# Transformer layer: two gated feed-forward blocks around gated linear attention

A Trainium2 kernel in Tile, and a series of changes to it. Each change is traced through the code, then its result is given.

The kernel runs one layer on a 1024 by 1024 input: a gated feed-forward block, a mixer of gated linear-attention heads, and a second feed-forward block, with layer norms between them. The operands of the feed-forward products are split into a high and a low `F32R` part, and `proj` and `down` sum three TensorE products per block in PSUM, `proj` two where `lo` is `None`. `ffn_pairs` takes two hidden blocks at a time and replaces eight block products by the seven in `PRODUCTS`, of which P6, P5, P7 and P3 take as token operands the sums that `token_sums` leaves in `self.sx`. SBUF tiles come from tags with a fixed number of slots, and `stage()` walks through the 4 `gs`, 4 `sn` and 9 `ev` slots as one ring of 17 indices. No semaphore is written by hand: the framework orders instructions by their reads and writes of tiles, and a new tile waits until a slot of its tag is released by the last access of an older one.

## The inputs

The reference program's inputs, by name, type and shape:

~~~text
x: float32 [1, 1024, 1024]
ffn1_w_gate: float32 [1, 1024, 2816]
ffn1_w_up: float32 [1, 1024, 2816]
ffn1_w_down: float32 [1, 2816, 1024]
ln1_g: float32 [1, 1024]
ln1_b: float32 [1, 1024]
w_in: float32 [1, 1024, 3608]
conv_w: float32 [1, 4, 1536]
a_log: float32 [1, 4]
dt_bias: float32 [1, 4]
gdn_norm_w: float32 [1, 128]
w_gk: float32 [1, 16, 256]
b_gk: float32 [1, 256]
gla_norm_w: float32 [1, 128]
w_out: float32 [1, 1024, 1024]
ln2_g: float32 [1, 1024]
ln2_b: float32 [1, 1024]
ffn2_w_gate: float32 [1, 1024, 2816]
ffn2_w_up: float32 [1, 1024, 2816]
ffn2_w_down: float32 [1, 2816, 1024]
ln3_g: float32 [1, 1024]
ln3_b: float32 [1, 1024]
~~~

## The kernel

This version passes the check below. Parts that the changes do not touch are left out, as marked.

~~~python
from contextlib import ExitStack
import numpy as np
import concourse.bass as bass
import concourse.bacc as bacc
import concourse.tile as tile
from concourse import mybir
from concourse.bass_utils import run_bass_kernel_spmd as _run
F32 = mybir.dt.float32
F32R = mybir.dt.float32r
U8 = mybir.dt.uint8
AF = mybir.ActivationFunctionType
ALU = mybir.AluOpType
AX = mybir.AxisListType.X
PSUM = bass.MemoryType.PSUM
P = 128
D = 1024
S = 1024
KB = 8
DFF = 2816
NF = DFF // P
HT = 512
NC = 4
HALVES = [slice(0, HT), slice(HT, D)]
ALPHA = 2.0 ** 0.25
LN_EPS = 1e-5 / ALPHA ** 2
RMS_EPS = 1e-6
BIG = 1.0e4
NH = 4
B0 = 16
LEVELS = (16,)
GLEVELS = (64, 32, 16, 8, 4, 2, 1)
C_ID, C_TRI, C_ONE, C_MP, C_MN, C_BD, C_E8 = 0, 128, 256, 384, 512, 640, 768
C_SEL = 768 + B0
C_END = C_SEL + 2
MASKW = P // 2 * len(GLEVELS)
BANKS = {"pa": 2, "pd": 3, "pm": 3}
BUFS = {"w": 6, "h": 3, "xf": 3, "wr": 7, "f": 4, "g": 6, "gs": 4, "sn": 4, "ev": 9, "raw": 1, "q": 1, "k": 2, "v": 1, "tt": 1, "z": 1, "on": 2, "am": 1, "pt": 1, "qd": 1, "vb": 1,
        "v0": 1, "v1": 1, "kd": 1, "mi": 1, "ui": 1, "wi": 2}
K1, K2 = 12, 8
PRODUCTS = (("P1", 0), ("P2", 1), ("P6", 0), ("P5", 1), ("P7", 0), ("P4", 0), ("P3", 1))
TURNS = "ggdgdgdgdgdgdudududduddudduu"
DEEP = 4
LAST = 4
AHEAD = 1
ORDER = (('L', 0), ('G', 0), ('G', 1), ('G', 2), ('G', 3), ('L', 1))
X0 = 6
EXTRA = ((12, 12, 24, 12, 48, 60), (0, 0, 0, 12, 72, 48))
PG = ((6, 11, 20, 26, 4, 4, 5, 7, 3, 6, 5, 1, 5), (9, 11, 20, 26, 6, 3, 4, 9, 3, 6, 3, 1, 6), (9, 11, 20, 26, 6, 4, 4, 7, 4, 6, 3, 1, 6), (9, 11, 20, 18, 6, 3, 2, 11, 3, 6, 6, 1, 6), (15, 11, 20, 26, 5, 4, 4, 7, 3, 6, 3, 1, 6), (8, 8, 20, 26, 6, 6, 4, 7, 4, 6, 3, 1, 6), (9, 11, 20, 26, 6, 1, 4, 9, 3, 5, 2, 1, 6), (9, 6, 20, 26, 6, 4, 2, 7, 3, 6, 3, 1, 6))
PL = ((10, 13, 5, 8, 5, 4), (13, 15, 5, 21, 5, 4), (10, 15, 5, 9, 4, 4), (23, 15, 5, 8, 5, 4))
PN = (42, 2, 27, 0)
# ... lines 51 to 64 left out
def masks():
    p = np.arange(P)[:, None]
    f = np.arange(P)[None, :]
    out = []
    for b in GLEVELS:
        i = np.arange(P).reshape(-1, 2, b)[:, 1, :].reshape(-1)[None, :]
        out.append((p // (2 * b) == i // (2 * b)) & (p % (2 * b) < b))
    return np.concatenate(out, axis=1).astype(np.float32)
class Layer:
    def __init__(self, tc, ctx, a):
        self.tc, self.nc, self.a = tc, tc.nc, a
        pool = lambda name, bufs, **kw: ctx.enter_context(tc.tile_pool(name=name, bufs=bufs, **kw))
        self.cp = pool("cp", 1)
        self.xp = pool("xp", 1)
        self.wp = pool("wp", 1)
        self.sl = pool("sl", 1)
        self.dp = pool("dp", 1, space=bass.MemoryType.DRAM)
# ... lines 82 to 88 left out
        self.accd = [self.dp.tile([P, D], F32, name=f"accd{c}", tag=f"accd{c}", bufs=1) for c in range(KB)]
        self.raw, self.sx = {}, {}
        self.x2d = {}
    def nm(self, s):
        self.n += 1
        return f"{s}_{self.n}"
    def bank(self, tag):
        return self.ps.tile([P, HT], F32, name=self.nm(tag), tag=tag, bufs=BANKS[tag])
    def wt(self, pool, shape, tag, bufs, dt=F32):
        return pool.tile([P] + shape, dt, name=self.nm(tag), tag=tag, bufs=bufs)
    def u(self, tag, pool=None):
        return self.wt(pool or self.mp, [HT], tag, BUFS[tag])
    def tiny(self, tag, w=NC):
        return self.wt(self.sp, [w], tag, 2)
    def phase(self, name, side=None):
        return self.tc.tile_pool(name=self.nm(name), bufs=1, reuse_waits="tile")
    def stage(self):
        self.staged = (self.staged + 1) % sum(BUFS[t] for t in ("gs", "sn", "ev"))
        n = self.staged
        for t in ("gs", "sn", "ev"):
            if n < BUFS[t]:
                return self.u(t, self.fx)
            n -= BUFS[t]
    def xtile(self, half, k):
        for x, t in ((self.xh, "xh"), (self.xl, "xl")):
            x[half][k] = self.wt(self.xp, [HT], f"{t}{half}{k}", 1, F32R)
        return self.xh[half][k], self.xl[half][k]
    def split(self, hi, lo, src):
        self.nc.scalar.copy(hi, src)
        self.nc.vector.tensor_tensor(lo, src, hi.bitcast(F32), ALU.subtract)
    def weight(self, src, pool=None, tag="w"):
        out = []
        for sl in HALVES:
            raw = self.u("wr", self.wp)
            self.nc.sync.dma_start(raw[:], src[:, sl])
            hi, lo = [self.wt(pool or self.wp, [HT], tag + t, BUFS[tag], F32R) for t in "hl"]
            self.split(hi[:], lo[:], raw[:])
            out.append((hi, lo))
        return out
    def constants(self, cp):
        nc = self.nc
        self.cst = cp.tile([P, C_END], F32, name="cst")
        self.ident = self.cst[:, C_ID:C_ID + P]
        self.lncol = cp.tile([P, 48], F32, name="lncol")
        self.msk = cp.tile([P, MASKW], U8, name="msk")
        self.small = cp.tile([P, 52], F32, name="small")
        self.rowb = cp.tile([P, 8], F32, name="rowb")
        self.wgk = cp.tile([P, 2 * P], F32, name="wgk")
    def load_constants(self):
        nc, a = self.nc, self.a
        nc.sync.dma_start(self.cst[:], a["cst"])
        nc.sync.dma_start(self.lncol[:], a["lncol"])
        for j in range(0, MASKW, HT):
            w = min(HT, MASKW - j)
            raw = self.u("wr", self.wp)
            nc.sync.dma_start(raw[:, 0:w], a["msk"][:, j:j + w])
            nc.scalar.copy(self.msk[:, j:j + w], raw[:, 0:w])
        nc.sync.dma_start(self.small[:], a["small"])
        nc.sync.dma_start(self.rowb[:], a["row"].partition_broadcast(P))
        nc.sync.dma_start(self.wgk[:], a["wgk"])
        nc.vector.tensor_scalar(self.small[:, 0:50], self.small[:, 0:50], 0.5, None, ALU.mult)
        nc.scalar.activation(self.rowb[:, 4:8], self.rowb[:, 4:8], AF.Exp)
    def load_x(self, half, k):
        h, l = self.xtile(half, k)
        raw = self.raw[half, k] = self.stage()
        self.nc.sync.dma_start(raw[:], self.a["xT"][half, k])
        self.split(h[:], l[:], raw[:])
        if half and k >= KB // 2:
            q = k - KB // 2
            self.token_sums(q, {(i, j): self.raw[i, 4 * j + q] for i in range(2) for j in range(2)})
    def spill(self, c, src):
        self.nc.sync.dma_start(self.accd[c][:], src)
    def load_acc(self, pool):
        for c in range(KB):
            self.acc[c] = self.wt(pool, [D], f"acc{c}", 1)
            self.nc.sync.dma_start(self.acc[c][:], self.accd[c][:])
    def add_out(self, t, c, d):
        self.nc.gpsimd.dma_start(self.accd[c][:, HALVES[d]], t[:], accum_op=ALU.add)
    def proj(self, w, half):
        nc = self.nc
        ps = self.bank("pa")
        xh, xl = self.xh[half], self.xl[half]
        for k in range(KB):
            yield 3
            hi, lo = w[k // 4]
            sl = slice(k % 4 * P, (k % 4 + 1) * P)
            nc.tensor.matmul(ps[:], hi[:, sl], xh[k][:], start=(k == 0), stop=False)
            nc.tensor.matmul(ps[:], hi[:, sl], xl[k][:], start=False, stop=(lo is None and k == KB - 1))
            if lo is not None:
                nc.tensor.matmul(ps[:], lo[:, sl], xh[k][:], start=False, stop=(k == KB - 1))
        return ps
    def down(self, hs, ws, half, scale, cs=range(4), sums=None, cuts=((0, HT), (HT, D)), ahead=1, out=False):
        nc = self.nc
        n = len(hs)
        units = [(c, d, cut) for d, cut in enumerate(cuts) for c in cs]
        while units:
            now, units = units[:ahead], units[ahead:]
            ahead = 1
            yield 3 * n * len(now)
            ps = [self.bank("pd")[:, 0:cut[1] - cut[0]] for c, d, cut in now]
            for part in (range(n - 1), range(n - 1, n)) if len(now) > 1 else (range(n),):
                for p, (c, d, cut) in zip(ps, now):
                    sl, ds = slice(c * P, (c + 1) * P), slice(cut[0] % HT, (cut[1] - 1) % HT + 1)
                    for i in part:
                        (hh, hl), (wh, wl) = hs[i], ws[i][cut[0] // HT]
                        nc.tensor.matmul(p, hh[:, sl], wh[:, ds], start=(i == 0), stop=False)
                        nc.tensor.matmul(p, hh[:, sl], wl[:, ds], start=False, stop=False)
                        nc.tensor.matmul(p, hl[:, sl], wh[:, ds], start=False, stop=(i == n - 1))
            for p, (c, d, cut) in zip(ps, now):
                if out == "first":
                    t = self.u("ev", self.fx)
                    nc.sync.dma_start(t[:], self.a["x"][4 * half + c][:, slice(*cut)])
                    nc.vector.scalar_tensor_tensor(t[:], p, scale / ALPHA, t[:], ALU.mult, ALU.add)
                    nc.sync.dma_start(self.accd[4 * half + c][:, slice(*cut)], t[:])
                    continue
                if out:
                    t = self.u("ev", self.fx)
                    nc.scalar.activation(t[:], p, AF.Copy, scale=scale / ALPHA)
                    self.add_out(t, 4 * half + c, d)
                    continue
                acc = self.acc[4 * half + c][:, slice(*cut)]
                nc.vector.scalar_tensor_tensor(acc, p, scale / ALPHA, acc, ALU.mult, ALU.add,
                                               accum_out=None if sums is None else sums[:, d:d + 1])
    def ln_norm(self, c):
        acc = self.acc[c]
        mv = self.ln_stats(c)
        self.nc.vector.tensor_scalar(acc[:], acc[:], mv[:, 0:1], mv[:, 3:4], ALU.subtract, ALU.mult)
    def ln_stats(self, c, cuts=2):
        nc = self.nc
        acc = self.acc[c]
        st = self.wt(self.sl, [4, 6], "st", 2)
        mv = self.wt(self.sl, [4], "mv", 3)
        w = D // cuts
        for j in range(cuts):
            nc.vector.bn_stats(st[:, j, :], acc[:, j * w:(j + 1) * w])
        nc.vector.bn_aggr(mv[:, 0:2], st[:, 0:cuts])
        nc.vector.tensor_scalar(mv[:, 2:3], mv[:, 1:2], LN_EPS, None, ALU.add)
        nc.gpsimd.tensor_tensor(mv[:, 3:4], mv[:, 2:3], self.mhalf[:, 0:1], ALU.pow)
        return mv
    def ln_row(self, i, d, tags="gb", bufs=1):
        out = []
        for j in range(2):
            t = self.wt(self.hp, [HT], tags[j], bufs)
            self.nc.sync.dma_start(t[:], self.a["lnrow"][2 * i + j, d * HT:(d + 1) * HT].partition_broadcast(P))
            out.append(t)
        return out
    def ln(self, i, half):
# ... lines 236 to 240 left out
        for k in range(KB):
# ... lines 242 to 249 left out
            if i:
                x = self.x2d[half, k] = self.dp.tile([P, HT], F32, name=self.nm("x2d"), tag=f"x2d{half}{k}", bufs=1)
                nc.sync.dma_start(x[:], xf[:])
            self.split(h[:], l[:], xf[:])
    def ln_rows(self, i, half):
        nc = self.nc
        cs = range(4 * half, 4 * half + 4)
        for d in range(2):
            g, b = self.ln_row(i, d)
            for c in cs:
                acc = self.acc[c][:, d * HT:(d + 1) * HT]
                nc.vector.tensor_tensor(acc, acc, g[:], ALU.mult)
                nc.vector.tensor_tensor(acc, acc, b[:], ALU.add)
    def out_stats(self, c, sums):
        nc = self.nc
        if not c:
            self.rows = [self.ln_row(2, 0), self.ln_row(2, 1, ("hh", "hl"), BUFS["h"])]
        if sums is None:
            mv = self.ln_stats(c, 4)
        else:
            mv, sq = self.wt(self.sl, [4], "mv", 3), self.wt(self.sl, [2], "sq", 2)
            nc.vector.tensor_scalar(mv[:, 0:1], sums[:, 0:1], sums[:, 1:2], 1.0 / D, ALU.add, ALU.mult)
# ... lines 272 to 280 left out
    def centre(self, c, mv, ds=(0, 1)):
        for d in ds:
            t = self.centred[c, d] = self.u("xf", self.hp)
            self.nc.vector.scalar_tensor_tensor(t[:], self.acc[c][:, HALVES[d]], mv[:, 0:1], self.rows[d][0][:],
                                                ALU.subtract, ALU.mult)
    def out_rows(self, c):
        nc = self.nc
        mv = self.mv[c]
        for d, ds in enumerate(HALVES):
            acc = self.acc[c][:, ds]
            if (c, d) not in self.centred:
                self.centre(c, mv, (d,))
            nc.vector.scalar_tensor_tensor(acc, self.centred[c, d][:], mv[:, 3:4], self.rows[d][1][:], ALU.mult, ALU.add)
            if c == KB - 1:
                nc.sync.dma_start(self.a["out"][c][:, ds], acc)
        if c < KB - 1:
            nc.sync.dma_start(self.a["out"][c], self.acc[c][:])
    def gate_silu(self, w, half, tanh):
        nc = self.nc
        ps = yield from self.proj(w, half)
        s = self.u(*self.scr)
        if tanh:
            nc.scalar.activation(s[:], ps[:], AF.Tanh, scale=0.5)
            nc.vector.scalar_tensor_tensor(s[:], s[:], 1.0, ps[:], ALU.add, ALU.mult)
        else:
            nc.scalar.activation(s[:], ps[:], AF.Silu)
        return s
    def up(self, w, half, s, pool, tags, bufs):
        ps = yield from self.proj(w, half)
        self.nc.vector.tensor_tensor(s[:], s[:], ps[:], ALU.mult)
        hs = [self.wt(pool, [HT], t, bufs, F32R) for t in tags]
        self.split(hs[0][:], hs[1][:], s[:])
        return hs
    def hidden(self, idx, f, halves, pool, tags, bufs, tanh=False):
        wgu = self.a[f"gu{idx}"]
        wg = self.weight(wgu[f, 0])
        ss, hs = {}, {}
        for half in halves:
            ss[half] = yield from self.gate_silu(wg, half, tanh)
        wu = self.weight(wgu[f, 1])
        for half in halves:
            hs[half] = yield from self.up(wu, half, ss[half], pool, tags, bufs)
        return hs
    def hidden_first(self, pool, tags, bufs):
        wgu = self.a["gu1"]
        wg = [[self.wt(self.wp, [HT], "w" + t, BUFS["w"], F32R) for t in "hl"] for _ in range(2)]
        cuts = (0, P, HT, D)
        for i in range(3):
            sl = slice(cuts[i], cuts[i + 1])
            raw = self.u("wr", self.wp)[:, 0:cuts[i + 1] - cuts[i]]
            self.nc.sync.dma_start(raw, wgu[0, 0][:, sl])
            self.split(*[t[:, cuts[i] % HT:(cuts[i + 1] - 1) % HT + 1] for t in wg[i // 2]], raw)
            self.load_x(0, i)
        for k in range(3, KB):
            self.load_x(0, k)
        wu = self.weight(wgu[0, 1])
        for k in range(KB):
            self.load_x(1, k // 2 + k % 2 * KB // 2)
        hs = {}
        for half in range(2):
            s = now(self.gate_silu(wg, half, False))
            hs[half] = now(self.up(wu, half, s, pool, tags, bufs))
        return hs
    def ffn(self, idx, fs, half, out=False):
        pool, tags, n = (self.fx, ("gh", "gl"), 4) if out else (self.hp, ("hh", "hl"), BUFS["h"])
        for i in range(0, len(fs), 2):
            hs = []
            for f in fs[i:i + 2]:
                h = yield from self.hidden(idx, f, (half,), pool, tags, n, not out)
                hs.append(h[half])
            ws = [self.weight(self.a[f"wd{idx}"][f]) for f in fs[i:i + 2]]
            yield from self.down(hs, ws, half, 0.5 if out else 0.25, ahead=AHEAD, out=out)
    def first_pair(self):
        hs = [self.hidden_first(self.fx, ("gh", "gl"), 4), now(self.hidden(1, 1, (0, 1), self.fx, ("gh", "gl"), 4))]
        ws = [self.weight(self.a["wd1"][f]) for f in range(2)]
        for half in range(2):
            now(self.down([h[half] for h in hs], ws, half, 0.5, out="first"))
    def last_blocks(self, fs):
        with self.phase("ep") as fx:
            self.hp = fx
            self.scr = "xf", fx
            self.load_acc(fx)
            for k in range(KB // 2):
                self.restore(1, k)
            for half in range(2):
                hs = [now(self.hidden(2, f, (half,), fx, ("gh", "gl"), BUFS["g"])) for f in fs]
                self.last_downs(fs, hs, half, fx)
    def last_downs(self, fs, hs, half, fx):
        ws = [self.weight(self.a["wd2"][f], *((fx, "f") if 2 * n < BUFS["f"] else ())) for n, f in enumerate(fs)]
        for c in range(4):
            sums = self.wt(self.sl, [2], "sums", 2) if c < 3 else None
            last = half == 1 and c == 3
            work = self.down([h[half] for h in hs], ws, half, 0.5, [c], sums,
                             ((0, HT), (HT, HT + HT // 2), (HT + HT // 2, D)) if last else ((0, HT), (HT, D)))
            for _ in range(2):
                next(work)
            if half or c:
                self.out_rows(4 * half + c - 1)
            now(work)
            self.out_stats(4 * half + c, sums)
        if half:
            self.out_rows(KB - 1)
    def restore(self, half, k):
        src = self.a["xT"][half, k] if not self.x2d else self.x2d[half, k][:]
        h, l = self.xtile(half, k)
        raw = self.u("wr", self.wp)
        self.nc.sync.dma_start(raw[:], src)
        self.split(h[:], l[:], raw[:])
    def token_sums(self, q, a):
        tt = self.nc.vector.tensor_tensor
        s1, s2 = self.stage(), self.stage()
        tt(s1[:], a[1, 0][:], a[1, 1][:], ALU.add)
        tt(s2[:], s1[:], a[0, 0][:], ALU.subtract)
        tt(a[0, 0][:], a[0, 0][:], a[1, 0][:], ALU.subtract)
        tt(a[0, 1][:], a[0, 1][:], s2[:], ALU.subtract)
        for n, t in (("P6", s2), ("P5", s1), ("P7", a[0, 0]), ("P3", a[0, 1])):
            hl = [self.wt(self.fs, [HT], f"s{n}{q}{e}", 1, F32R) for e in "hl"]
            self.split(hl[0][:], hl[1][:], t[:])
            self.sx[n, q] = hl
    def token_sums_of(self, q):
        a = {}
        for i, j in ((1, 0), (1, 1), (0, 0), (0, 1)):
            a[i, j] = self.stage()
            self.nc.sync.dma_start(a[i, j][:], self.x2d[i, 4 * j + q][:])
        self.token_sums(q, a)
    def tokens(self, n):
        x = lambda half, j: [(self.xh[half][k], self.xl[half][k]) for k in range(4 * j, 4 * j + 4)]
        return {"P1": lambda: x(0, 0), "P2": lambda: x(0, 1), "P4": lambda: x(1, 1)}.get(n, lambda: [self.sx[n, q] for q in range(4)])()
    def weight_sums(self, order, b11, b12, b21, b22):
        tt = self.nc.vector.tensor_tensor
        def load(src):
            t = self.u("wr", self.wp)
            self.nc.sync.dma_start(t[:], src)
            return t
        def parts(t):
            hl = [self.wt(self.wp, [HT], "w" + e, BUFS["w"], F32R) for e in "hl"]
            self.split(hl[0][:], hl[1][:], t[:])
            return hl
        t11, t21 = load(b11), load(b21)
        yield parts(t11)
        t12, t22 = load(b12), load(b22)
        yield parts(t21)
        t2 = self.u("wr", self.wp)
        tt(t11[:], t12[:], t11[:], ALU.subtract)
        tt(t2[:], t22[:], t11[:], ALU.subtract)
        yield parts(t2)
        yield parts(t11)
        for n in order:
            if n == "P3":
                yield parts(t22)
            elif n == "P4":
                tt(t21[:], t21[:], t2[:], ALU.subtract)
                yield parts(t21)
            else:
                tt(t12[:], t22[:], t12[:], ALU.subtract)
                yield parts(t12)
    def project(self, ops, hid, up):
        nc = self.nc
        tt, copy = nc.vector.tensor_tensor, nc.scalar.copy
        banks, kept = [], {}
        def keep(n, bank):
            kept[n] = self.u("sn", self.fx)
            copy(kept[n][:], bank[:])
        def done(n, w):
            if not up:
                g = self.u("gs", self.fx)
                if w is None:
                    nc.scalar.activation(g[:], banks[0][:], AF.Silu)
                else:
                    t, bank = w
                    tt(g[:], t[:], bank[:], ALU.add)
# ... lines 452 to 455 left out
            if w is None:
                tt(g[:], g[:], banks[0][:], ALU.mult)
            else:
                t, bank = w
                tt(t[:], t[:], bank[:], ALU.add)
# ... lines 461 to 463 left out
        for n, b in PRODUCTS:
            yield
            op = ops[n]
            if not banks:
                banks.extend(self.bank("pa") for _ in range(2))
            ps = banks[b]
            for q, (xh, xl) in enumerate(self.tokens(n)):
                sl = slice(q * P, (q + 1) * P)
                new = n in ("P1", "P2", "P5") and q == 0
                nc.tensor.matmul(ps[:], op[0][:, sl], xh[:], start=new, stop=False, skip_group_check=True)
                nc.tensor.matmul(ps[:], op[0][:, sl], xl[:], start=False, stop=False, skip_group_check=True)
# ... lines 475 to 481 left out
            elif n == "P3":
                done("12", (kept["P6"], ps))
            else:
                done("21", None)
        if up:
            s1, s2 = self.u("sn", self.fx), self.u("sn", self.fx)
            tt(s1[:], hid["21"][:], hid["22"][:], ALU.add)
            tt(s2[:], s1[:], hid["11"][:], ALU.subtract)
            tt(hid["21"][:], hid["11"][:], hid["21"][:], ALU.subtract)
            tt(hid["12"][:], hid["12"][:], s2[:], ALU.subtract)
            for n, t in (("P6", s2), ("P5", s1), ("P7", hid["21"]), ("P3", hid["12"])):
                self.hidden_part(hid, n, t)
    def hidden_part(self, hid, n, t):
        room = {"P1": 0, "P2": 1, "P4": 2, "P6": 3}
        if n in room:
            hl = [self.wt(self.xp, [HT], f"x{e}1{room[n]}", 1, F32R) for e in "hl"]
        else:
            hl = [self.wt(self.fx, [HT], "g" + e, 4, F32R) for e in "hl"]
        self.split(hl[0][:], hl[1][:], t[:])
        hid[n] = hl
    def down_sums(self, ops, hid, scale):
        nc = self.nc
        banks, ev = [], {}
        def product(n, c):
            if not banks:
                banks.extend(self.bank(t) for t in ("pd", "pm", "pm", "pm", "pd", "pd"))
            hh, hl = hid[n]
            op = ops[n]
            new = n in ("P1", "P2", "P5")
            b = "a" if n in ("P1", "P6", "P7", "P4") else "b"
            ps, sl = banks[c if b == "a" else 4 + c % 2], slice(c * P, (c + 1) * P)
            nc.tensor.matmul(ps[:], hh[:, sl], op[0][:], start=new, stop=False, skip_group_check=True)
            nc.tensor.matmul(ps[:], hh[:, sl], op[1][:], start=False, stop=False, skip_group_check=True)
            nc.tensor.matmul(ps[:], hl[:, sl], op[0][:], start=False, stop=True, skip_group_check=True)
            i, j = {"P1": (0, 0), "P2": (0, 0), "P6": (0, 1), "P3": (0, 1), "P5": (1, 1), "P7": (1, 1), "P4": (1, 0)}[n]
            if n in ("P2", "P3", "P7"):
                t = ev.pop((i, j, c))
                nc.vector.scalar_tensor_tensor(t[:], ps[:], scale, t[:], ALU.mult, ALU.add)
            else:
                t = ev[i, j, c] = self.u("ev", self.fx)
                nc.scalar.activation(t[:], ps[:], AF.Copy, scale=scale)
            if n in ("P2", "P3", "P7", "P4"):
# ... lines 524 to 530 left out
    def ffn_pairs(self, idx, fs):
        gu, wd = self.a[f"gu{idx}"], self.a[f"wd{idx}"]
        def quarters(m0, m1, rows):
            q = [m[:, sl] for m in (m0, m1) for sl in HALVES]
            return (q[0], q[1], q[2], q[3]) if rows else (q[0], q[2], q[1], q[3])
        first = ("P1", "P2", "P6", "P5")
        turns, need = [], []
        def plan(f, before, kinds):
            hid = {}
            work, asks = {}, {}
            for kind in "gud":
                if kind == "d":
                    if not before:
                        continue
                    order, blocks = ("P3", "P7", "P4"), quarters(wd[before[0]], wd[before[0] + 1], True)
                    asks[kind] = [["P1"], ["P2"], [], [], ["P6"], [], ["P5"], ["P3"], [], [], ["P7"], [], ["P4"], []]
                else:
                    if f is None:
                        continue
                    order, blocks = ("P7", "P4", "P3"), quarters(gu[f, kind == "u"], gu[f + 1, kind == "u"], False)
                    asks[kind] = [[n] for n in first + order]
                ops = {}
                make = self.down_sums(ops, before[1], 0.5 / ALPHA) if kind == "d" else self.project(ops, hid, kind == "u")
                next(make)
                work[kind] = make, ops, self.weight_sums(order, *blocks)
            for kind in kinds:
                if kind in work:
                    make, ops, weights = work[kind]
                    for n in asks[kind].pop(0):
                        need.append((ops, n, weights))
                    turns.append((make, len(need)))
            return f, hid
        before = None
        for f in range(fs.start, fs.stop, 2):
            before = plan(f, before, TURNS)
        plan(None, before, "d" * 14)
        made = 0
        for make, asked in turns:
            while made < min(asked + DEEP, len(need)):
                ops, n, weights = need[made]
                ops[n] = next(weights)
                made += 1
            next(make, None)
    def chunk(self, t, c):
        return t[:, c * P:(c + 1) * P]
    def v2(self, ap):
        return ap.rearrange("p (c t) -> p c t", t=P)
    def bc2(self, ap):
        return ap.unsqueeze(1).to_broadcast([P, NC, P])
    def sc2(self, ap):
        return ap.unsqueeze(2).to_broadcast([P, NC, P])
    def transposes(self, srcs, tag="pm"):
        ps = self.bank(tag)
        for c, s in enumerate(srcs):
            self.nc.tensor.transpose(self.chunk(ps, c), s, self.ident)
        return ps
    def misc(self, half):
# ... lines 588 to 590 left out
        for sl in HALVES:
            raw = self.u("wr", self.wp)
            nc.sync.dma_start(raw[:], self.a["win"][0, :, sl])
            hi = self.wt(self.wp, [HT], "wh", BUFS["w"], F32R)
            nc.scalar.copy(hi[:], raw[:])
            twice = lambda t: t.rearrange("p (k w) -> p k w", w=P)[:, :, P // 2:]
            nc.vector.tensor_tensor(twice(hi), twice(raw), twice(hi).bitcast(F32), ALU.subtract)
            w.append((hi, None))
        bd = sm("bd", 32)
# ... lines 600 to 606 left out
        nc.vector.tensor_tensor(bdv, bdv, self.v2(pt[:])[:, :, 96:104], ALU.add)
        be, z, e, r, s2, q, g = [sm(n) for n in ("be", "zz", "ee", "rr", "s2", "qq", "gg")]
        v = lambda t: t.rearrange("p (c h) -> p c h", h=4)
        row = lambda k: self.rowb[:, 4 * k:4 * k + 4].unsqueeze(1).to_broadcast([P, 4, 4])
# ... lines 611 to 618 left out
        nc.vector.tensor_tensor(e[:], e[:], r[:], ALU.mult)
        nc.vector.tensor_tensor(s2[:], e[:], e[:], ALU.mult)
        nc.vector.tensor_scalar(q[:], s2[:], 1.0 / 17.0, None, ALU.mult)
        for n in (15, 13, 11, 9, 7, 5, 3):
            nc.vector.scalar_tensor_tensor(q[:], q[:], 1.0 / n, s2[:], ALU.add, ALU.mult)
        nc.vector.scalar_tensor_tensor(q[:], q[:], 1.0, e[:], ALU.add, ALU.mult)
        nc.vector.tensor_scalar(q[:], q[:], 2.0, None, ALU.mult)
# ... lines 626 to 637 left out
    def gmask(self, b):
        i = GLEVELS.index(b)
        return self.msk[:, P // 2 * i:P // 2 * (i + 1)]
    def hcol(self, t, h):
        return t.rearrange("p (c h) -> p c h", h=4)[:, :, h]
    def conv(self, h, t, half, w):
        nc = self.nc
        ps = yield from self.proj(w, half)
        r = self.wt(self.mp, [HT + 3], "raw", BUFS["raw"])
        cw = lambda j: self.small[:, (4 * t + h) * 4 + j:(4 * t + h) * 4 + j + 1]
        y = self.u("qkv"[t])
        if half == 0:
            nc.gpsimd.memset(r[:, 0:3], 0.0)
        else:
            nc.vector.tensor_copy(r[:, 0:3], self.halo[h, t][:, 0:3])
        nc.scalar.copy(r[:, 3:], ps[:])
# ... lines 654 to 681 left out
    def pull(self, n, skip=0):
        while n > 0 and len(self.urgent) + len(self.filler) > skip:
            q, i = (self.urgent, skip) if skip < len(self.urgent) else (self.filler, skip - len(self.urgent))
            g = q[i]
            try:
# ... lines 687 to 690 left out
            if v < 0:
                self.pull(-v, skip + 1)
                n += v
            else:
                n -= v
    def drain(self, g):
        for v in g:
            if v < 0:
                self.pull(-v, sum(x is g for x in self.urgent[:1]))
        for q in (self.urgent, self.filler):
            if g in q:
                q.remove(g)
    def gdn_prep(self, h, half):
        qkv = [None] * 3
        for t in (1, 0, 2):
            qkv[t] = yield from self.conv(h, t, half, self.weight(self.a["win"][1 + 4 * h + t]))
        if half == 0:
            s = self.S[h] = self.wt(self.sp, [P], f"S{h}", 1)
            self.nc.gpsimd.memset(s[:], 0.0)
        self.ready["G", h, half] = qkv
# ... lines 711 to 898 left out
    def gla(self, p, half, free):
# ... lines 900 to 921 left out
        N = 1.0 / 16.0
# ... lines 923 to 940 left out
        for i, hb in enumerate(GLEVELS):
# ... lines 942 to 949 left out
            if i:
                nc.vector.tensor_tensor(pairs(ke)[:, :, 0, :], pairs(k)[:, :, 0, :], ev[:, :, 0, :], ALU.mult)
            else:
                nc.vector.tensor_tensor(ke[:], k[:], e[:], ALU.mult)
            qe = self.u("vb")
            qv = qe.rearrange("p (h n w) -> p h n w", h=2, w=hb)
            for h in range(2):
                nc.vector.tensor_tensor(qv[:, h], pairs(qb[h])[:, :, 1, :], ev[:, :, 1, :], ALU.mult)
            pull(3)
            ps = self.bank("pm")
            pv = ps[:].rearrange("p (h c i) -> p h c i", h=2, c=NC)
            qc = qe.rearrange("p (h c i) -> p h c i", h=2, c=NC)
            for c in C2:
                nc.tensor.matmul(pv[:, :, c, :], ch(ke, c), qc[:, :, c, :], start=True, stop=True)
            mask = self.gmask(hb).rearrange("p (n w) -> p n w", w=hb)
            mask = mask.unsqueeze(1).to_broadcast([P, NC, P // (2 * hb), hb])
            for h in range(2):
                nc.vector.copy_predicated(at[h].rearrange("p (c n t w) -> p c n t w", c=NC, t=2, w=hb)[:, :, :, 1, :], mask,
                                          ps[:, HT // 2 * h:HT // 2 * (h + 1)].rearrange("p (c n w) -> p c n w", c=NC, w=hb))
        free()
        on = [self.u("on"), self.u("on")]
        state = self.SB[p]
        for c in C2:
            pull(5)
            po = self.bank("pm")
            for h in range(2):
                pc = ch(po, h)
                nc.tensor.matmul(pc, ch(qs, c), state[:, h * P:(h + 1) * P], start=True, stop=False)
                nc.tensor.matmul(pc, ch(at[h], c), v(h, c), start=False, stop=True)
            pn = self.bank("pm")
            for h in range(2):
                nc.tensor.matmul(ch(pn, h), ch(kt, c), v(h, c), start=True, stop=True)
            for h in range(2):
                hs, cs = slice(64 * h, 64 * h + 64), slice(h * P, (h + 1) * P)
                nc.vector.scalar_tensor_tensor(state[hs, cs], state[hs, cs], gl[hs, c:c + 1], pn[hs, cs],
                                               ALU.mult, ALU.add)
            sso = self.tiny("sso2", 2)
            junk = self.wt(self.sp, [P], "junk", 1)
            for h in range(2):
                nc.scalar.activation(junk[:], ch(po, h), AF.Square, accum_out=sso[:, h:h + 1])
            nc.vector.tensor_scalar(sso[:], sso[:], 1.0 / P, 64.0 * RMS_EPS, ALU.mult, ALU.add)
            nc.gpsimd.tensor_tensor(sso[:], sso[:], self.mhalf[:, 0:2], ALU.pow)
            for h in range(2):
                nc.vector.tensor_scalar(ch(on[h], c), ch(po, h), sso[:, h:h + 1], None, ALU.mult)
        return on, half, 4 + 2 * p, 21 + 6 * p, self.small[:, 49:50]
    def run(self):
        self.mhalf = self.cp.tile([P, 4], F32, name="mhalf")
        self.nc.gpsimd.memset(self.mhalf[:], -0.5)
        self.halo, self.S, self.SB = {}, [None] * NH, [None] * 2
        self.staged = 0
        with self.phase("fs") as self.fs, self.phase("fa") as self.fx:
            self.scr = "gs", self.fx
            self.first_pair()
            self.ffn_pairs(1, range(2, K1))
        with self.phase("ap") as ap:
            self.load_acc(ap)
            with self.phase("hp") as self.hp, self.phase("kp") as kp, self.phase("sp") as self.sp, self.phase("mp") as self.mp:
                self.scr = "xf", self.hp
                self.constants(kp)
                self.load_constants()
                for k in range(KB // 2):
                    self.restore(1, k)
                self.middle()
            for c in range(KB):
                self.spill(c, self.acc[c][:])
        with self.phase("fs") as self.fs, self.phase("fb") as self.fx:
            self.scr = "gs", self.fx
            for q in range(KB // 2):
                now(self.ffn(2, range(q * K2 // 4, (q + 1) * K2 // 4), 1, True))
                self.token_sums_of(q)
            self.ffn_pairs(2, range(K2, NF - LAST))
        self.last_blocks(range(NF - LAST, NF))
    def middle(self):
        self.urgent, self.filler, self.ready = [], [], {}
        prep = lambda u, half: (self.gdn_prep if u[0] == "G" else self.gla_prep)(u[1], half)
        self.filler.append(self.ffn(1, range(K1, NF), 1))
        self.drain(self.ffn(1, range(K1, NF), 0))
        self.pull(X0)
        self.ln(0, 0)
        rows = [(0, 0)]
        for half in range(2):
            tasks = [self.misc(half), prep(ORDER[0], half)]
            if half:
                self.urgent += tasks
                self.ln(1, 0)
                rows.append((1, 0))
                self.filler.append(self.ffn(2, range(K2), 0))
            for t in tasks:
                self.drain(t)
            for n, u in enumerate(ORDER):
                nxt = []
                def free():
                    if n + 1 < len(ORDER):
                        nxt.append(prep(ORDER[n + 1], half))
                        self.urgent.extend(nxt)
                self.pull(EXTRA[half][n])
                done = (self.gdn if u[0] == "G" else self.gla)(u[1], half, free)
                for r in rows:
                    self.ln_rows(*r)
                rows = []
                for t in self.urgent[:]:
                    self.drain(t)
                self.urgent.append(self.finish(*done))
            if not half:
                for t in self.filler[:]:
                    self.drain(t)
# ... lines 1056 to 1063 left out
def now(work):
    while True:
        try:
            next(work)
        except StopIteration as e:
            return e.value
def build(tc, aps):
    with ExitStack() as ctx:
        Layer(tc, ctx, aps).run()
# ... lines 1073 to 1112 left out
def kernel(**inputs):
    arrays = layout(inputs)
    nc = bacc.Bacc("TRN2", target_bir_lowering=False, num_devices=1, dynamic_dma_scratch_size=4096)
    aps = {}
    for name, a in arrays.items():
        aps[name] = nc.dram_tensor(name, a.shape, mybir.dt.from_np(a.dtype), kind="ExternalInput").ap()
    out = nc.dram_tensor("out_0_dram", (KB, P, D), F32, kind="ExternalOutput")
    aps["out"] = out.ap()
    with tile.TileContext(nc) as tc:
        build(tc, aps)
    r = _run(nc, [arrays], core_ids=[0])
    return np.asarray(r.results[0]["out_0_dram"]).reshape(1, S, D)
~~~

## The check

Each version is built for the chip and then run in the instruction-level simulator with its race detector on. The run must end, and the outputs must be finite and agree with the reference within bounds. A version can fail by a data race (a PSUM bank conflict among them), a semaphore race, a deadlock, NaN or inf, wrong values, a read of memory that it has not written, or a refusal by the build. The simulator fills memory that was never written with NaN and refuses most reads of bytes that still belong to an earlier tile. Tile gives a tile its slot at its first write; tiles of one tag take their slots in the order in which the code first writes them, while other ready work may be reordered; a deadlock over slots is found when the kernel is built.

## Change 1, to the kernel above

~~~diff
--- before.py
+++ after.py
@@ -153,9 +153,6 @@
         raw = self.raw[half, k] = self.stage()
         self.nc.sync.dma_start(raw[:], self.a["xT"][half, k])
         self.split(h[:], l[:], raw[:])
-        if half and k >= KB // 2:
-            q = k - KB // 2
-            self.token_sums(q, {(i, j): self.raw[i, 4 * j + q] for i in range(2) for j in range(2)})
     def spill(self, c, src):
         self.nc.sync.dma_start(self.accd[c][:], src)
     def load_acc(self, pool):
@@ -340,6 +337,9 @@
         for half in range(2):
             s = now(self.gate_silu(wg, half, False))
             hs[half] = now(self.up(wu, half, s, pool, tags, bufs))
+            if not half:
+                for q in range(KB // 2):
+                    self.token_sums(q, {(i, j): self.raw[i, 4 * j + q] for i in range(2) for j in range(2)})
         return hs
     def ffn(self, idx, fs, half, out=False):
         pool, tags, n = (self.fx, ("gh", "gl"), 4) if out else (self.hp, ("hh", "hl"), BUFS["h"])
@@ -388,7 +388,7 @@
         self.split(h[:], l[:], raw[:])
     def token_sums(self, q, a):
         tt = self.nc.vector.tensor_tensor
-        s1, s2 = self.stage(), self.stage()
+        s1, s2 = [self.u("wr", self.wp) for _ in range(2)] if self.raw else [self.stage(), self.stage()]
         tt(s1[:], a[1, 0][:], a[1, 1][:], ALU.add)
         tt(s2[:], s1[:], a[0, 0][:], ALU.subtract)
         tt(a[0, 0][:], a[0, 0][:], a[1, 0][:], ALU.subtract)
@@ -998,7 +998,7 @@
         self.halo, self.S, self.SB = {}, [None] * NH, [None] * 2
         self.staged = 0
         with self.phase("fs") as self.fs, self.phase("fa") as self.fx:
-            self.scr = "gs", self.fx
+            self.scr = "wr", self.wp
             self.first_pair()
             self.ffn_pairs(1, range(2, K1))
         with self.phase("ap") as ap:
~~~

The change moves `token_sums` from `load_x` into `hidden_first` after half 0, draws its `s1` and `s2` from `wr` while `self.raw` is non-empty, and puts the first phase's `self.scr` in `wr`. Two things are to be checked: whether all sixteen `self.raw` tiles keep their `stage()` slots until `token_sums` has read them, and whether the seven `wr` slots always free in first-write order.

`hidden_first` calls `load_x` sixteen times, and `self.staged` runs from 1 to 16. That puts 3 tiles in `gs`, 4 in `sn` and 9 in `ev`, against bufs of 4, 4 and 9. The half 0 tile `s = self.u(*self.scr)` and the pair `s1`, `s2` are in `wr`, and the next `ev` tile comes in `down` with `out="first"`, after all four `token_sums` calls. Each `self.raw` tile belongs to one `q` only, and `token_sums` overwrites those of half 0 after the `split` in `load_x` that reads them. All sixteen keep their slots.

`wr` has 7 slots. A tile of `weight` ends at its `split`, and `weight_sums` is unchanged. The half 0 `s` ends at the `split` in `up`, before the first `token_sums`; each call then holds two tiles, which end at their own splits. `hidden(1, 1, (0, 1), ...)` holds two `s` tiles beside at most two from `weight`. `self.raw` stays non-empty, so `token_sums_of` also takes two, after `ffn` is done with its own. The `wr` tiles that must be held together fit in the seven slots, so first-write order always proceeds.

Verdict: it passes the check.

Result: the version passed the check.

## Change 2, on top of change 1

~~~diff
--- before.py
+++ after.py
@@ -388,7 +388,7 @@
         self.split(h[:], l[:], raw[:])
     def token_sums(self, q, a):
         tt = self.nc.vector.tensor_tensor
-        s1, s2 = [self.u("wr", self.wp) for _ in range(2)] if self.raw else [self.stage(), self.stage()]
+        s1, s2 = self.stage(), self.stage()
         tt(s1[:], a[1, 0][:], a[1, 1][:], ALU.add)
         tt(s2[:], s1[:], a[0, 0][:], ALU.subtract)
         tt(a[0, 0][:], a[0, 0][:], a[1, 0][:], ALU.subtract)
~~~

The change makes `token_sums` take `s1` and `s2` from `stage()` in every call, where it took them from `wr` while `self.raw` was non-empty. Two things are to be checked: whether the slot that `s2` needs is free before the operation that reads `a[0, 0]` and writes `s2`, and whether the `stage()` rotation stays clear of live tiles in `token_sums_of`.

After sixteen loads `self.staged` is 16, and `gs` holds `self.raw[0, 0]`, `[0, 1]` and `[0, 2]` in three of four slots; the `gate_silu` scratch is in `wr`. In `token_sums(0)`, `s1` has index 0 and takes the fourth slot. `s2` has index 1, again `gs`.

Its first write, `tt(s2[:], s1[:], a[0, 0][:], ALU.subtract)`, itself reads `s1` and `raw[0, 0]`. `raw[0, 1]` is read by the write of q=1's `s2`, index 3, a `gs` tile queued behind. `raw[0, 2]` waits for q=2, whose `s1` has index 4, in `sn`. There `raw[0, 3]` to `[0, 6]` fill all four slots: `[0, 4]` needs q=0's `s2`, `[0, 5]` q=1's, `[0, 6]` q=2's, and `[0, 3]` needs q=3, whose `s1` is queued behind in `sn`. No `gs` or `sn` slot is ever released.

`token_sums_of` would start at index 8 and take six indices per call, at most 6 `ev`, 3 `gs` or 4 `sn`, so it would fit. The build deadlocks on `hidden_first`'s tiles.

Verdict: it deadlocks.

Result: the version deadlocked.

~~~text
DeadlockException: Deadlock detected!
Tile gs_70_270 (needed by I-272, InstTensorTensor from kernel.py::393) is waiting for a slot of tag 'gs' of pool 'fa_2' (bufs=4); all of that tag's slots are held by gs_10_98, gs_14_108, gs_18_118, gs_69_269.
Tile sn_89_313 (needed by I-315, InstTensorTensor from kernel.py::392) is waiting for a slot of tag 'sn' of pool 'fa_2' (bufs=4); all of that tag's slots are held by sn_21_124, sn_24_130, sn_27_136, sn_30_142.
Tile wh_211_864 (needed by I-866, InstTensorCopy from kernel.py::117) is waiting for a slot of tag 'wh' of pool 'wp' (bufs=6); all of that tag's slots are held by wh_189_771, wh_191_775, wh_193_780, wh_198_801, wh_201_820, wh_206_842.
[cut]
~~~

## Change 3, to the kernel above

~~~diff
--- before.py
+++ after.py
@@ -340,6 +340,10 @@
         for half in range(2):
             s = now(self.gate_silu(wg, half, False))
             hs[half] = now(self.up(wu, half, s, pool, tags, bufs))
+            if not half:
+                for q in range(KB // 2):
+                    self.token_sums(q, {(i, j): self.raw[i, 4 * j + q] for i in range(2) for j in range(2)})
+        self.raw = {}
         return hs
     def ffn(self, idx, fs, half, out=False):
         pool, tags, n = (self.fx, ("gh", "gl"), 4) if out else (self.hp, ("hh", "hl"), BUFS["h"])
~~~

The change adds a loop of `token_sums` calls after half 0 in `hidden_first`, keeps the calls in `load_x`, and empties `self.raw` at the end. Two things are to be checked: whether the added calls read `self.raw` tiles that still hold the original tokens, and whether each `stage()` slot reused during `load_x` belongs to a tile with no access still to come.

The call in `load_x` already runs `tt(a[0, 0][:], a[0, 0][:], a[1, 0][:], ALU.subtract)` and the matching line on `a[0, 1]` in place. The added call starts from `a00 - a10`. Its `s2` is therefore too large by `a10`, `a[0, 0]` becomes `a00 - 2*a10`, and `a[0, 1]` loses `s2` twice and `a10` once. `self.sx[n, q] = hl` replaces the good entries, so P6, P7 and P3 get wrong tokens; only P5 is right.

In `load_x`, `raw[1, 6]` is the fifth `gs` tile, while `raw[0, 0]` still has accesses to come. The added calls take indices 8 to 15, all `ev`, and need nothing from `gate_silu`, so they can run early. Added calls 0 and 1 release `raw[0, 0]` and `raw[0, 1]`. For q=2 both `s1` sums can run before `s2`, which releases `raw[1, 6]`; q=3 does likewise in `sn`. Slots never close a circle.

The kernel builds and runs, and `project` uses the wrong sums for five pairs of hidden blocks.

Verdict: it gives wrong values.

Result: the version gave wrong values.

~~~text
output 0 (1, 1024, 1024): relative error 2.862e-01 (under 2e-2 is asked for); farthest at (0, 294, 1008): -1.0238978862762451 for -16.357152938842773
~~~

## Change 4, on top of change 1

~~~diff
--- before.py
+++ after.py
@@ -340,6 +340,7 @@
             if not half:
                 for q in range(KB // 2):
                     self.token_sums(q, {(i, j): self.raw[i, 4 * j + q] for i in range(2) for j in range(2)})
+        self.raw = {}
         return hs
     def ffn(self, idx, fs, half, out=False):
         pool, tags, n = (self.fx, ("gh", "gl"), 4) if out else (self.hp, ("hh", "hl"), BUFS["h"])
@@ -998,7 +999,7 @@
         self.halo, self.S, self.SB = {}, [None] * NH, [None] * 2
         self.staged = 0
         with self.phase("fs") as self.fs, self.phase("fa") as self.fx:
-            self.scr = "wr", self.wp
+            self.scr = "gs", self.fx
             self.first_pair()
             self.ffn_pairs(1, range(2, K1))
         with self.phase("ap") as ap:
~~~

The change empties `self.raw` at the end of `hidden_first` and puts the first phase's `self.scr` back in `gs`. Two things are to be checked: whether `gate_silu` finds a free `gs` slot for half 0 while `self.raw` tiles are live, and whether `token_sums_of`, now drawing `s1` and `s2` from `stage()`, takes only slots whose earlier tiles can be released.

The sixteen loads leave 3 tiles in `gs`, 4 in `sn` and 9 in `ev`. The half 0 tile of `gate_silu` is the fourth in `gs`, which has 4 slots. Its last read is the `split` in `up`, and neither waits for `token_sums`. While `self.raw` is non-empty, `s1` and `s2` use 2 of 7 `wr` slots, so all four calls can finish and release the three `gs` loads without a new `gs` tile, and half 1 gets a slot for its own. `hidden(1, 1, (0, 1), ...)` then holds two.

`self.staged` is still 16 when `token_sums_of` starts in the new pool of `self.phase("fb")`. Each call takes four loads and then `s1`, `s2`: q=0 takes 4 `gs` and 2 `sn`; q=1, 2 `sn` and 4 `ev`; q=2, 5 `ev` and 1 `gs`; q=3, 3 `gs` and 3 `sn`. Each fits within 4, 4 and 9. The `ffn` before it ends its `gs` tiles in `up` and its `ev` tiles in `add_out`, and earlier calls end theirs within `token_sums`, so every slot needed is released.

Verdict: it passes the check.

Result: the version passed the check.

## Change 5, on top of change 1

~~~diff
--- before.py
+++ after.py
@@ -340,6 +340,7 @@
             if not half:
                 for q in range(KB // 2):
                     self.token_sums(q, {(i, j): self.raw[i, 4 * j + q] for i in range(2) for j in range(2)})
+        self.raw = {}
         return hs
     def ffn(self, idx, fs, half, out=False):
         pool, tags, n = (self.fx, ("gh", "gl"), 4) if out else (self.hp, ("hh", "hl"), BUFS["h"])
~~~

The change empties `self.raw` at the end of `hidden_first`, so that later `token_sums` calls take `s1` and `s2` from `stage()` and not from `wr`. Two things are to be checked: whether the six `stage()` tiles of each `token_sums_of` call get slots alongside the `gs` and `ev` tiles of `ffn`, and whether nothing after `hidden_first` needs an entry of `self.raw`.

`self.staged` is 16 after the loads, and with `s1` and `s2` in `wr` there the index stays 16 until the second phase. The four `token_sums_of` calls then use 24 indices from 0: 4 `gs` and 2 `sn`; 2 `sn` and 4 `ev`; 5 `ev` and 1 `gs`; 3 `gs` and 3 `sn`. The pool of `self.phase("fb")` has 4, 4 and 9 slots. Each call follows `now(self.ffn(...))`, whose `gs` tiles are last read by `split` in `up` and whose `ev` tiles are last read by the DMA in `add_out`. Neither reads anything that `token_sums_of` writes, so these slots come free and code order can always proceed.

In the printed code, entries of `self.raw` are read only in `hidden_first`, before the new line. `token_sums` tests only whether it is empty, and `token_sums_of` builds its own `a` from `self.x2d`. The sums that `tokens` needs are in `self.sx`, in tiles of `self.fs`. Emptying the dictionary removes no recorded access of a tile, so the first phase keeps its order and its values.

Verdict: it passes the check.

Result: the version passed the check.

## Change 6, on top of change 4

~~~diff
--- before.py
+++ after.py
@@ -389,7 +389,7 @@
         self.split(h[:], l[:], raw[:])
     def token_sums(self, q, a):
         tt = self.nc.vector.tensor_tensor
-        s1, s2 = [self.u("wr", self.wp) for _ in range(2)] if self.raw else [self.stage(), self.stage()]
+        s1, s2 = self.stage(), self.stage()
         tt(s1[:], a[1, 0][:], a[1, 1][:], ALU.add)
         tt(s2[:], s1[:], a[0, 0][:], ALU.subtract)
         tt(a[0, 0][:], a[0, 0][:], a[1, 0][:], ALU.subtract)
~~~

The change makes `token_sums` take `s1` and `s2` from `stage()` in every call, with `self.scr` in `gs` during the first phase. Two things are to be checked: whether `gate_silu`'s half 0 tile releases its `gs` slot before `s1` needs one, and whether `s2` of the first `token_sums` call can get a slot while the `self.raw` tiles are still to be read.

`gs` has 4 slots. Three go to `self.raw[0, 0]`, `[0, 1]` and `[0, 2]`, the fourth to the half 0 tile of `gate_silu`. That tile is last read by `split` in `up`, which needs no token sum, so its slot is released. `s1` of `token_sums(0)`, index 0 after 16, takes it.

`s2` has index 1, also `gs`. The write `tt(s2[:], s1[:], a[0, 0][:], ALU.subtract)` reads two of the holders, `s1` and `raw[0, 0]`. `raw[0, 1]` is read when q=1 writes its `s2`, index 3, a later `gs` tile. `raw[0, 2]` belongs to q=2, whose `s1` has index 4 and needs `sn`. All four `sn` slots hold `raw[0, 3]` to `raw[0, 6]`: `[0, 4]`, `[0, 5]` and `[0, 6]` are each updated from the `s2` of q=0, 1 and 2, and `[0, 3]` waits for q=3, whose `s1` stands behind in `sn`. So `gs` waits for `sn` and `sn` for `gs`, with 4 of 4 slots held in each, and the build deadlocks.

Verdict: it deadlocks.

Result: the version deadlocked.

~~~text
DeadlockException: Deadlock detected!
Tile sn_89_313 (needed by I-315, InstTensorTensor from kernel.py::393) is waiting for a slot of tag 'sn' of pool 'fa_2' (bufs=4); all of that tag's slots are held by sn_21_124, sn_24_130, sn_27_136, sn_30_142.
Tile gs_70_270 (needed by I-272, InstTensorTensor from kernel.py::394) is waiting for a slot of tag 'gs' of pool 'fa_2' (bufs=4); all of that tag's slots are held by gs_10_98, gs_14_108, gs_18_118, gs_69_269.
Tile ev_151_594 (needed by I-595, InstDMACopy from kernel.py::197) is waiting for a slot of tag 'ev' of pool 'fa_2' (bufs=9); all of that tag's slots are held by ev_149_583, ev_33_148, ev_42_166, ev_48_178, ev_51_184, ev_54_190, ev_57_196, ev_60_202, ev_63_208.
[cut]
~~~

## Change 7, on top of change 5

~~~diff
--- before.py
+++ after.py
@@ -389,7 +389,7 @@
         self.split(h[:], l[:], raw[:])
     def token_sums(self, q, a):
         tt = self.nc.vector.tensor_tensor
-        s1, s2 = [self.u("wr", self.wp) for _ in range(2)] if self.raw else [self.stage(), self.stage()]
+        s1, s2 = self.stage(), self.stage()
         tt(s1[:], a[1, 0][:], a[1, 1][:], ALU.add)
         tt(s2[:], s1[:], a[0, 0][:], ALU.subtract)
         tt(a[0, 0][:], a[0, 0][:], a[1, 0][:], ALU.subtract)
~~~

The change makes `token_sums` take `s1` and `s2` from `stage()` in every call, with `self.scr` in `wr` during the first phase. Two things are to be checked: whether the `gs` tag has slots for both `s1` and `s2` beside the `self.raw` tiles it holds after half 0, and whether the `stage()` rotation in `token_sums_of` meets only releasable tiles.

With `self.scr` in `wr`, `gs` holds three `self.raw` tiles after half 0, `[0, 0]`, `[0, 1]` and `[0, 2]`, and has one slot free. `token_sums(0)` draws indices 0 and 1, two `gs` tiles. `s1` takes the free slot, which leaves `s2` with none.

For `s2` to be written, a holder must go. `s1` and `raw[0, 0]` are inputs of that very subtraction. `raw[0, 1]` lasts until q=1's `s2`, index 3, which is later in `gs`. `raw[0, 2]` waits for q=2's `s1`, index 4 in `sn`. `sn` is full with `raw[0, 3]` to `[0, 6]`: `tt(a[0, 1][:], a[0, 1][:], s2[:], ALU.subtract)` ties `[0, 4]`, `[0, 5]` and `[0, 6]` to the `s2` of q=0, 1 and 2, and `[0, 3]`, the `a[0, 0]` of q=3, waits for that call's `s1`, queued behind. The circle is closed, and the build deadlocks.

In `token_sums_of` the ring would go on from index 8, with at most 6 `ev`, 3 `gs` and 4 `sn` tiles in one call, all releasable. The line `self.raw = {}` plays no part, since no printed line tests it any more.

Verdict: it deadlocks.

Result: the version deadlocked.

~~~text
DeadlockException: Deadlock detected!
Tile gs_70_270 (needed by I-272, InstTensorTensor from kernel.py::394) is waiting for a slot of tag 'gs' of pool 'fa_2' (bufs=4); all of that tag's slots are held by gs_10_98, gs_14_108, gs_18_118, gs_69_269.
Tile sn_89_313 (needed by I-315, InstTensorTensor from kernel.py::393) is waiting for a slot of tag 'sn' of pool 'fa_2' (bufs=4); all of that tag's slots are held by sn_21_124, sn_24_130, sn_27_136, sn_30_142.
Tile wh_211_864 (needed by I-866, InstTensorCopy from kernel.py::117) is waiting for a slot of tag 'wh' of pool 'wp' (bufs=6); all of that tag's slots are held by wh_189_771, wh_191_775, wh_193_780, wh_198_801, wh_201_820, wh_206_842.
[cut]
~~~
